# A change to a kernel

A Trainium2 kernel in Tile. Each change is traced through the code before it is run; then its result is given, and at the end why.

## The inputs

From the reference program:

~~~python
D_MODEL = 1024
BATCH = 1
SEQ = 512
DEPTH = 2
CTX_LEN = 256
GRID_W = 64
N_BRANCH = 3
NA_HEADS = 8
NA_DH = 64
NA_KH = 8
NA_KW = 16
MLA_HEADS = 8
MLA_NOPE = 64
MLA_ROPE = 32
MLA_V = 64
MLA_Q_RANK = 384
MLA_KV_RANK = 256
MLA_QBLOCK = 128
LRU_W = 512
LRU_BLOCKS = 8
LRU_BS = LRU_W // LRU_BLOCKS
LRU_C = 8.0
CONV_W = 4
D_FF = 4 * D_MODEL
ROPE_BASE = 10000.0
EPS = 1e-6
NEG = -1e30
NA_WIDTH = NA_HEADS * NA_DH
MLA_WIDTH = MLA_HEADS * MLA_V
MLA_QK = MLA_NOPE + MLA_ROPE
SPLITS = (NA_WIDTH, NA_WIDTH, NA_WIDTH, MLA_Q_RANK, MLA_KV_RANK, MLA_ROPE, LRU_W, LRU_W, N_BRANCH * D_MODEL)
IN_COLS = sum(SPLITS)
kernel_name = "hybrid_na_mla_rglru_prefix_block"
~~~

The reference program's inputs, by name, type and shape:

~~~text
x: float32 [1, 512, 1024]
c: float32 [1, 1024]
ctx: float32 [1, 256, 1024]
c_ctx: float32 [1024]
w_mod: float32 [2, 1024, 6144]
b_mod: float32 [2, 6144]
g_mix: float32 [2, 1024]
g_mlp: float32 [2, 1024]
w_in: float32 [2, 1024, 6304]
na_q_gain: float32 [2, 64]
na_k_gain: float32 [2, 64]
na_rpb: float32 [2, 8, 15, 31]
mla_qa_gain: float32 [2, 384]
w_q_b: float32 [2, 384, 768]
mla_kva_gain: float32 [2, 256]
w_kv_b: float32 [2, 256, 1024]
mla_q_gain: float32 [2, 96]
mla_k_gain: float32 [2, 96]
lru_conv_w: float32 [2, 4, 512]
lru_conv_b: float32 [2, 512]
lru_wa: float32 [2, 2, 8, 64, 64]
lru_ba: float32 [2, 2, 512]
lru_wx: float32 [2, 2, 8, 64, 64]
lru_bx: float32 [2, 2, 512]
lru_lambda: float32 [2, 2, 512]
w_na_o: float32 [2, 512, 1024]
w_mla_o: float32 [2, 512, 1024]
w_lru_o: float32 [2, 512, 1024]
w_o: float32 [2, 1024, 1024]
w_ff1: float32 [2, 1024, 4096]
w_ff2: float32 [2, 4096, 1024]
~~~

## The kernel

This version passes the check below. Parts that the changes do not touch are left out, as marked.

~~~python
import math
from contextlib import ExitStack
import numpy as np
import concourse.bacc as _bacc
import concourse.bass as bass
import concourse.tile as tile
from concourse import mybir
from concourse._compat import with_exitstack
from concourse.bass_utils import run_bass_kernel_spmd
F32 = mybir.dt.float32
F32R = mybir.dt.float32r
BF16 = mybir.dt.bfloat16
I32 = mybir.dt.int32
AF = mybir.ActivationFunctionType
ALU = mybir.AluOpType
AX = mybir.AxisListType.X
D = 1024
LAT = 512
CTX = 256
TOK = LAT + CTX
ROWS = 8
COLS = 64
H = 8
KT = 8
LW = 512
EPS = 1e-6
NEG = -1e30
S_NQ, S_NK, S_NV, S_MQ, S_MKV, S_LU, S_LG, S_G = 0, 512, 1024, 1536, 1920, 2208, 2720, 3232
V_GMIX, V_GMLP, V_BMOD, V_CW, V_CB, V_BA, V_BX, V_LAM = 0, 8, 16, 64, 80, 84, 92, 100
V_QA, V_KVA, V_NAQ, V_NAK, V_MQN, V_MKN = 108, 111, 113, 114, 115, 116
NV = 117
NPG = 46
NRAW = 2
ROPE_PERM = np.concatenate([np.arange(0, 8), np.arange(16, 24), np.arange(8, 16), np.arange(24, 32)])
def _cut(w, c0, m):
    k = w.shape[0]
    return w[:, c0:c0 + m].reshape(k // 128, 128, m).transpose(1, 0, 2)
def _page_shape(key):
    kind = key[0]
    if kind in ("in", "o", "ff1", "ff2", "lru"):
        return 8, 128
    if kind == "tok":
        return key[5], key[3]
    if kind == "qb":
        return key[4], 384
    if kind == "kvb":
        return 2, 512
    if kind == "br":
        return 8, 128
    raise KeyError(kind)
# ... lines 51 to 91 left out
        for half in range(2):
# ... lines 93 to 103 left out
def _offsets(depth):
    off, at = {}, 0
    for k in _all_keys(depth):
        a, b = _page_shape(k)
        off[k] = at
        at += 128 * a * b
    return off, at
def _na_key_tiles(n):
    return {0: [0, 1], 1: [0, 1, 2], 2: [1, 2, 3], 3: [2, 3]}[n]
def _bias_layout():
    col = {}
    at = 0
    for n in range(4):
        col[n] = at
        at += 128 * len(_na_key_tiles(n))
    return col, at
@with_exitstack
def kernel_body(ctx: ExitStack, tc: tile.TileContext, A: dict, order: list, record: bool, tap=None):
    nc = tc.nc
    ctx.enter_context(tc.manual_schedule())
    depth = A["vec"].shape[0]
    woff, _ = _offsets(depth)
    act, dve, pool, pe = nc.scalar, nc.vector, nc.gpsimd, nc.tensor
    if tap is None:
        tap = lambda *a: None
    LA, LOOK = 4, 1
    mark = getattr(tap, "mark", lambda *a: None)
    cst = ctx.enter_context(tc.tile_pool(name="cst", bufs=1))
    sml = ctx.enter_context(tc.tile_pool(name="sml", bufs=2))
    wp = ctx.enter_context(tc.tile_pool(name="wp", bufs=1))
    tp = ctx.enter_context(tc.tile_pool(name="tp", bufs=1))
    psp = ctx.enter_context(tc.tile_pool(name="psp", bufs=1, space=bass.MemoryType.PSUM))
    drp = ctx.enter_context(tc.tile_pool(name="drp", bufs=1, space=bass.MemoryType.DRAM))
    cnt = [0]
    def nm(s):
        cnt[0] += 1
        return f"{s}_{cnt[0]}"
    def pg(name, dt=F32):
        return tp.tile([128, TOK], dt, tag="t", bufs=NPG, name=nm(name))
    def ld(name):
        return tp.tile([128, TOK], F32, tag="ld", bufs=4, name=nm(name))
    def dps(name):
        return psp.tile([128, 1024], F32, tag="D", bufs=2, name=nm(name))
    def aps(name):
        return psp.tile([128, 512], F32, tag="A", bufs=4, name=nm(name))
    def small(name, shape, dt=F32, bufs=2):
        return sml.tile(shape, dt, tag=name, bufs=bufs, name=nm(name))
    class Stream:
        def __init__(self):
            self.nraw = self.nsp = self.nget = 0
            self.mode = "PD"
            self.raw, self.hl = {}, {}
        def load(self, j):
            while self.nraw <= j and self.nraw < len(order):
                k = order[self.nraw]
                a, b = _page_shape(k)
                t = wp.tile([128, 1024], F32, tag="wr", bufs=NRAW, name=nm("wr"))[:, :a * b]
                nc.sync.dma_start(t, A["wst"][woff[k]:woff[k] + 128 * a * b].rearrange("(p n) -> p n", p=128))
                self.raw[self.nraw] = t
                self.nraw += 1
        def split(self, j):
            while self.nsp <= j and self.nsp < len(order):
                self.load(self.nsp)
                t = self.raw.pop(self.nsp)
                a, b = _page_shape(order[self.nsp])
                hi = wp.tile([128, 1024], F32R, tag="wh", bufs=8, name=nm("wh"))[:, :a * b]
                lo = wp.tile([128, 1024], F32R, tag="wh", bufs=8, name=nm("wl"))[:, :a * b]
                mode = self.mode if self.mode != "alt" else ("AP", "PD")[self.nsp % 2]
                if mode[0] == "A":
                    act.activation(hi, t, AF.Copy)
                else:
                    pool.tensor_scalar(hi, t, 1.0, 0.0, op0=ALU.mult, op1=ALU.add)
                if mode[1] == "D":
                    dve.tensor_tensor(out=lo, in0=t, in1=hi, op=ALU.subtract)
                else:
                    pool.tensor_tensor(out=lo, in0=t, in1=hi, op=ALU.subtract)
                self.hl[self.nsp] = (hi.rearrange("p (a b) -> p a b", a=a), lo.rearrange("p (a b) -> p a b", a=a))
                self.nsp += 1
        def get(self, key):
            if record:
                order.append(key)
            assert order[self.nget] == key, (order[self.nget], key)
            self.split(self.nget)
            self.nget += 1
            return self.hl.pop(self.nget - 1)
        def ahead(self):
            if not record:
                self.split(self.nget + LOOK)
                self.load(self.nget + LOOK + 1)
    W = Stream()
    class Background:
        def __init__(self):
            self.q = []
            self.rate = 1.0
            self.credit = 0.0
        def add(self, g, front=False):
            self.q.insert(0, g) if front else self.q.append(g)
            return g
        def step(self):
            self.credit += self.rate
            while self.credit >= 1:
                self.credit -= 1
                while self.q:
                    if next(self.q[0], self) is self:
                        self.q.pop(0)
                    else:
                        break
        def finish(self, g):
            while g in self.q:
                for _ in self.q[0]:
                    pass
                self.q.pop(0)
            for _ in g:
                pass
    bg = Background()
    ident = cst.tile([128, 128], F32, name="ident")
    ones_f = cst.tile([128, 128], F32, name="ones_f")
    dve.memset(ones_f, 1.0)
    ones = cst.tile([128, 128], F32R, name="ones")
    dve.tensor_copy(ones, ones_f)
    junk = cst.tile([128, TOK], BF16, name="junk")
    junk_a = cst.tile([128, 96], BF16, name="junk_a")
    rope = cst.tile([128, 2, 4, 32], F32, name="rope")
    vec = [cst.tile([128, NV], F32, name=f"vec{i}") for i in range(depth)]
    rep = [cst.tile([128, 64], F32, name=f"rep{i}") for i in range(depth)]
    mods = [cst.tile([128, 2, 48], F32, name=f"mods{i}") for i in range(depth)]
    cT = cst.tile([128, 8, 2], F32, name="cT")
    th_d = [drp.tile([24, 128, TOK], F32, name=f"th_d{i}") for i in range(depth)]
    o_d = [drp.tile([8, 128, TOK], F32, name=f"o_d{i}") for i in range(depth)]
    x_d = drp.tile([8, 128, LAT], F32, name="x_d")
    def spread_c():
        sB[:] = [pg("sB") for _ in range(3)]
        for s in range(2):
            ps = dps("sB")
            for j in range(KT):
                pe.matmul(ps[:, 128 * j:128 * j + 128], sT[:, j, s:s + 1].to_broadcast([128, 128]), ident, start=True, stop=True)
            act.activation(sB[s], ps[:, :768], AF.Copy)
            act.activation(sB[2][:, 256 * s:256 * s + 256], ps[:, 768:], AF.Copy)
    wscp = []
    def load_sc(n):
        for _ in range(n):
            j = len(wscp)
            c = min(768, 8192 - 768 * j)
            t = pg("wsc")
            nc.sync.dma_start(t[:, :c], A["wsc"][:, 768 * j:768 * j + c])
            wscp.append(t)
# ... lines 250 to 258 left out
    sT = cst.tile([128, 8, 2], F32, name="sT")
# ... lines 260 to 286 left out
    def mods_gen(i):
        for g in range(5 if i == 0 else 0, 16):
            yield from mod_group(i, g, (0, 1) if i < depth - 1 or g < 6 else (0,))
    mbg = Background()
    def split_sb(src, hi, lo):
        act.activation(hi, src, AF.Copy)
        dve.tensor_tensor(out=lo, in0=src, in1=hi, op=ALU.subtract)
    def split_ps(ps, hi, lo, scale=None, late=None):
        if scale is None:
            act.activation(hi, ps, AF.Copy)
        else:
            act.activation(hi, ps, AF.Copy, scale=scale)
        def low():
            if scale is None:
                dve.tensor_tensor(out=lo, in0=ps, in1=hi, op=ALU.subtract)
            else:
                dve.scalar_tensor_tensor(out=lo, in0=ps, scalar=scale, in1=hi, op0=ALU.mult, op1=ALU.subtract)
        low() if late is None else late.append(low)
    def rsqrt_small(y, ss, n, mul):
        v = small("rs_v", [128, 24])[:, :n]
        t = small("rs_t", [128, 24])[:, :n]
        dve.tensor_scalar(v, ss, mul, EPS, op0=ALU.mult, op1=ALU.add)
        yi = y.bitcast(I32)
        dve.tensor_scalar(yi, v.bitcast(I32), 1, None, op0=ALU.arith_shift_right)
        dve.tensor_scalar(yi, yi, -1, 0x5F3759DF, op0=ALU.mult, op1=ALU.add)
        dve.tensor_scalar(v, v, -0.5, None, op0=ALU.mult)
        for _ in range(3):
            dve.tensor_tensor(out=t, in0=y, in1=y, op=ALU.mult)
            dve.tensor_tensor(out=t, in0=t, in1=v, op=ALU.mult)
            dve.scalar_tensor_tensor(out=y, in0=t, scalar=1.5, in1=y, op0=ALU.add, op1=ALU.mult)
    def bc(ap, n):
        return ap.rearrange("p (t o) -> p t o", o=1).to_broadcast([128, ap.shape[1], n])
    def segs(n):
        return ((0, 512), (512, n)) if n > 512 else ((0, n),)
    def mm_T(ps, wh, wl, hi, lo, sg, kts, at=None):
        for k in range(kts):
            for wt, mv in ((wh, hi), (wh, lo), (wl, hi)):
                for a, b in sg:
                    pe.matmul(ps[:, a:b], wt[:, k, :], mv[k][:, a:b], start=k == 0 and wt is wh and mv is hi,
                              stop=k == kts - 1 and wt is wl)
            if k == at:
                W.ahead()
            bg.step()
            mbg.step()
    def T_tile(key, hi, lo, sg, name):
        wh, wl = W.get(key)
        ps = dps(name)
        mm_T(ps, wh, wl, hi, lo, sg, KT, at=0)
        return ps
    class Norm:
        def __init__(self, i, xs, gcol, sccol, shcol, groups):
            self.i, self.xs, self.groups, self.shcol = i, xs, groups, shcol
            self.cols = (gcol, sccol)
            self.ss = [None] * len(groups)
            self.H, self.L, self.G, self.R, self.sq = [None] * KT, [None] * KT, {}, {}, {}
        def stat(self, k, g, spread=False):
            _, a, b = self.groups[g]
            n = b - a
            sq, hi, lo = pg("sq"), pg("sqh", F32R), pg("sql", F32R)
            act.activation(sq[:, :n], self.xs[k][:, a:b], AF.Square)
            if spread:
                pool.tensor_scalar(hi[:, :n], sq[:, :n], 1.0, 0.0, op0=ALU.mult, op1=ALU.add)
                dve.tensor_tensor(out=lo[:, :n], in0=sq[:, :n], in1=hi[:, :n], op=ALU.subtract)
            else:
                split_sb(sq[:, :n], hi[:, :n], lo[:, :n])
            self.sq[k, g] = (hi, lo)
        def sum(self, k, g):
            _, a, b = self.groups[g]
            n = b - a
            if k == 0:
                self.ss[g] = aps("ss")
            hi, lo = self.sq.pop((k, g))
            for mv in (hi, lo):
                pe.matmul(self.ss[g][:, :n], ones, mv[:, :n], start=k == 0 and mv is hi, stop=k == KT - 1 and mv is lo)
        def rstd(self, g):
            s, a, b = self.groups[g]
            n = b - a
            nt = n // 128
            y = small("rstd", [128, 4])[:, :nt]
            ss = small("ssd", [128, 4])[:, :nt]
            for t in range(nt):
                dve.scalar_tensor_tensor(out=junk[:, :128], in0=self.ss[g][:, 128 * t:128 * t + 128], scalar=1.0, in1=ident,
                                         op0=ALU.mult, op1=ALU.mult, accum_out=ss[:, t:t + 1])
            rsqrt_small(y, ss, nt, 1.0 / D)
            self.R[g] = pg("R")
            pool.tensor_tensor(out=self.R[g][:, :n].rearrange("p (t n) -> p t n", n=128),
                               in0=ident.rearrange("p (t n) -> p t n", t=1).to_broadcast([128, nt, 128]),
                               in1=bc(y, 128), op=ALU.mult)
        def spread(self, g):
            _, a, b = self.groups[g]
            n = b - a
            ps = aps("R")
            pe.matmul(ps[:, :n], ones_f, self.R[g][:, :n], start=True, stop=True)
            act.activation(self.R[g][:, :n], ps[:, :n], AF.Copy)
        def gain(self, g, k0=0, k1=8):
            i, s = self.i, self.groups[g][0]
            if g not in self.G:
                self.G[g] = small("G", [128, 8], bufs=4)
            dve.scalar_tensor_tensor(out=self.G[g][:, k0:k1], in0=mods[i][:, s, self.cols[1] + k0:self.cols[1] + k1], scalar=1.0,
                                     in1=vec[i][:, self.cols[0] + k0:self.cols[0] + k1], op0=ALU.add, op1=ALU.mult)
        def scale_x(self, k, g, eng=dve):
            s, a, b = self.groups[g]
            t = pg("xn")
            eng.tensor_tensor(out=t[:, :b - a], in0=self.xs[k][:, a:b], in1=self.R[g][:, :b - a], op=ALU.mult)
            return t
        def shift(self, k, g, t):
            i = self.i
            s, a, b = self.groups[g]
            pool.tensor_scalar(t[:, :b - a], t[:, :b - a], self.G[g][:, k:k + 1],
                               mods[i][:, s, self.shcol + k:self.shcol + k + 1], op0=ALU.mult, op1=ALU.add)
            if self.H[k] is None:
                self.H[k], self.L[k] = pg("h", F32R), pg("l", F32R)
        def split(self, k, g, t):
            s, a, b = self.groups[g]
            split_sb(t[:, :b - a], self.H[k][:, a:b], self.L[k][:, a:b])
        def finish(self, g, wait):
            self.rstd(g)
            for _ in range(wait):
                yield
            self.spread(g)
            yield
            self.gain(g)
            prev = None
            for k in range(KT):
                t = self.scale_x(k, g)
                self.shift(k, g, t)
                yield
                if prev is not None:
                    self.split(k - 1, g, prev)
                prev = t
            self.split(KT - 1, g, prev)
            yield
    def proj_tok(keys_, hi, lo, toks, N):
        ds_ = []
        for _ in range(2):
            d = dps("pt")
            ds_ += [d[:, 0:512], d[:, 512:1024]]
        ds_ += [aps("pt") for _ in range(toks - 4)]
        kk = 0
        total = sum(_page_shape(k)[0] for k in keys_)
        for key in keys_:
            wh, wl = W.get(key)
            nk = _page_shape(key)[0]
            for k in range(nk):
                for t in range(toks):
                    c = slice(128 * t, 128 * t + 128)
                    o = ds_[t][:, :N]
                    pe.matmul(o, hi[kk][:, c], wh[:, k, :], start=kk == 0, stop=False)
                    pe.matmul(o, hi[kk][:, c], wl[:, k, :], start=False, stop=False)
                    pe.matmul(o, lo[kk][:, c], wh[:, k, :], start=False, stop=kk == total - 1)
                kk += 1
                if k == 0:
                    W.ahead()
                bg.step()
                mbg.step()
        return ds_
    def norm_tail(nr, g, wait):
        yield
        nr.sum(6, g)
        yield
        nr.sum(7, g)
        yield from nr.finish(g, wait)
    bias_col, bias_w = _bias_layout()
    class Softmax:
        def __init__(self, S, sg, P, bias):
            self.S, self.sg, self.P, self.bias = S, sg, P, bias
            self.l2, self.nmx = small("l2", [128, 2], bufs=6), small("nmx", [128, 1], bufs=6)
        def maxima(self):
            if self.bias is not None:
                (c0, w0), (c1, w1) = self.sg
                m2 = small("m2", [128, 2], bufs=6)
                dve.tensor_tensor_reduce(out=self.P[:, :w0], in0=self.S[:, c0:c0 + w0], in1=self.bias, scale=1.0, scalar=-3.0e38,
                                         op0=ALU.add, op1=ALU.max, accum_out=m2[:, 0:1])
                dve.reduce_max(m2[:, 1:2], self.S[:, c1:c1 + w1], axis=AX)
                dve.tensor_scalar(self.nmx, m2[:, 0:1], m2[:, 1:2], -1.0, op0=ALU.max, op1=ALU.mult)
            else:
                (c0, w), = self.sg
                dve.reduce_max(self.nmx, self.S[:, c0:c0 + w], axis=AX, negate=True)
        def exp(self):
            if self.bias is not None:
                (c0, w0), (c1, w1) = self.sg
                act.activation(self.P[:, :w0], self.P[:, :w0], AF.Exp, bias=self.nmx, accum_out=self.l2[:, 0:1])
                act.activation(self.P[:, w0:w0 + w1], self.S[:, c1:c1 + w1], AF.Exp, bias=self.nmx, accum_out=self.l2[:, 1:2])
            else:
                (c0, w), = self.sg
                act.activation(self.P[:, :w], self.S[:, c0:c0 + w], AF.Exp, bias=self.nmx, accum_out=self.l2[:, 0:1])
        def scale(self):
            w = sum(n for _, n in self.sg)
            if self.bias is not None:
                dve.tensor_tensor(out=self.l2[:, 0:1], in0=self.l2[:, 0:1], in1=self.l2[:, 1:2], op=ALU.add)
            rl = small("rl", [128, 1], bufs=6)
            dve.reciprocal(rl, self.l2[:, 0:1])
            pool.tensor_scalar(self.P[:, :w], self.P[:, :w], rl, 1.0, op0=ALU.mult, op1=ALU.mult)
# ... lines 480 to 492 left out
    def v_evac(Vs, t, ps):
        b = 4 * t
        while b < 4 * t + 4:
            e = min(4 * t + 4, (b // 6 + 1) * 6)
            dst = Vs[b // 6][:, 128 * (b % 6):128 * (b % 6) + 128 * (e - b)].rearrange("p (r q d) -> p r q d", q=4, d=64)
            src = ps[:, 64 * (b - 4 * t):64 * (e - 4 * t)].rearrange("p (r q d) -> p r q d", q=2, d=64)
            if e == 4 * t + 4 and b == 4 * t:
                split_ps(src, dst[:, :, 0:4:3, :], dst[:, :, 1:3, :])
            else:
                dve.tensor_copy(dst[:, :, 0:4:3, :], src)
                dve.tensor_tensor(out=dst[:, :, 1:3, :], in0=src, in1=dst[:, :, 0:4:3, :], op=ALU.subtract)
            b = e
    def v_block(Vs, t, h):
        b = 4 * t + h % 4
        return Vs[b // 6][:, 128 * (b % 6):128 * (b % 6) + 128]
    class Pipe:
        def __init__(self, LA, getqk, getv, getbias, geto, fill):
            self.LA, self.getqk, self.getv, self.getbias, self.geto, self.fill = LA, getqk, getv, getbias, geto, fill
            self.pend, self.pv, self.vq, self.soft, self.late = [], {}, [], None, []
        def feed(self, groups):
            for g in groups:
                st = {"g": g}
                for e in range(2):
                    u = (st, e)
                    sm = self.s_step(u)
                    sm.maxima()
                    self.scale()
                    self.fill()
                    self.pop(len(self.pend) >= self.LA, sm)
                    self.pend.append(u)
        def scale(self):
            if self.soft is not None:
                self.soft.scale()
                self.soft = None
        def pop(self, take=True, sm=None):
            if sm is None:
                self.scale()
            u = self.pend.pop(0) if take and self.pend else None
            if u is not None:
                for _ in self.t_step(u):
                    pass
            if sm is not None:
                sm.exp()
                self.soft = sm
            self.flush()
            if u is not None:
                while self.vq:
                    self.v_step(self.vq.pop(0))
                if u[1] == 1:
                    self.vq.append(u[0])
# ... lines 543 to 555 left out
        def flush(self):
            for f in self.late:
                f()
            self.late = []
        def s_step(self, u):
# ... lines 561 to 566 left out
            S = dps("S")
# ... lines 568 to 578 left out
            P = pg("P")
# ... lines 580 to 586 left out
        def t_step(self, u):
            st, e = u
            h, pair, win, union, biased = st["g"]
            P = st.pop(("P", e))
# ... lines 591 to 596 left out
            for p_ in range(len(st["hi"])):
# ... lines 598 to 600 left out
                T = aps("T")
# ... lines 602 to 605 left out
                split_ps(src, st["hi"][p_][:, j0:j0 + m, 128 * e:128 * e + 128],
                         st["lo"][p_][:, j0:j0 + m, 128 * e:128 * e + 128], late=self.late)
                yield
        def v_step(self, st):
            h, pair, win, union, biased = st["g"]
            V = self.getv(h)
# ... lines 612 to 617 left out
            ops = []
            for j, t in enumerate(union):
                who = [e for e in range(2) if t in win[e] + [4, 5]]
                a, b = 128 * who[0], 128 * (who[-1] + 1)
                for part in ("hi", "lo"):
                    ops.append((t, st[part][j // 3][:, j % 3, a:b], c0 + a, c0 + b))
            for i_, (t, mv, a, b) in enumerate(ops):
                pe.matmul(o[:, a:b], v_block(V, t, h), mv, start=i_ == 0, stop=i_ == len(ops) - 1, skip_group_check=True)
            if pair[0] != 0:
                del self.pv[key]
# ... lines 628 to 633 left out
                tmp = pg("ot")
                act.activation(tmp[own, :n], o[oth, :n], AF.Copy)
                dve.tensor_tensor(out=dst[own, d0:d0 + n], in0=o[own, :n], in1=tmp[own, :n], op=ALU.add)
    two = ((0, 0, 512), (1, 512, 768))
    mark("L0 norm1")
    shp = {}
    def load_sh(g, js):
        for j in js:
            shp[g, j] = pg("wsh")
            nc.sync.dma_start(shp[g, j], A["wmod"][0, g, j])
    nrm = Norm(0, x, V_GMIX, 8, 0, two)
    load_sc(2)
    load_sh(0, (3, 0))
    for k in range(KT):
        for g in range(2):
            nrm.stat(k, g, True)
            nrm.sum(k, g)
    for g in range(2):
        nrm.rstd(g)
    spread_c()
    for g in range(2):
        nrm.spread(g)
    xn = {}
    first = [("in", 0, S_LG + 128 * j) for j in range(3)]
    W.mode = "PP"
# ... lines 659 to 661 left out
    W.mode = "PD"
    for k in range(1, KT):
# ... lines 664 to 666 left out
        load_sc(2 if k in (1, 4) else 1)
    load_sc(11 - len(wscp))
    nc.sync.dma_start(rope, A["rope"])
    for i in range(depth):
        nc.sync.dma_start(rep[i], A["rep"][i])
        if i:
            nc.sync.dma_start(vec[i], A["vec"][i])
    pss = [dps("lg"), dps("lg"), None]
    pss[2] = (aps("lg"), aps("lg"))
    shacc = cst.tile([128, 2, 8, 2], F32, name="shacc")
    def scale_mm(k):
        ps = aps("scp")
        for j in range(KT):
            n = 8 * k + j
            pe.matmul(ps[:, 0:2], wscp[n // 6][:, 128 * (n % 6):128 * (n % 6) + 128], sT[:, j, :], start=j == 0, stop=j == KT - 1)
        return ps
    def scale_add(k, ps):
        dve.tensor_tensor(out=mods[0][:, :, 8 + k], in0=ps[:, 0:2], in1=vec[0][:, V_BMOD + 8 + k:V_BMOD + 9 + k].to_broadcast([128, 2]),
                          op=ALU.add)
        for g in range(2):
            nrm.gain(g, k, k + 1)
    def shift_col(k):
        t, tail = shp.pop((k // 3, k % 3)), shp[k // 3, 3]
        for s in range(2):
            dve.scalar_tensor_tensor(out=junk, in0=t, scalar=1.0, in1=sB[s], op0=ALU.mult, op1=ALU.mult,
                                     accum_out=shacc[:, s, k, 0:1])
            dve.scalar_tensor_tensor(out=junk[:, 0:256], in0=tail[:, 256 * (k % 3):256 * (k % 3) + 256], scalar=1.0,
                                     in1=sB[2][:, 256 * s:256 * s + 256], op0=ALU.mult, op1=ALU.mult,
                                     accum_out=shacc[:, s, k, 1:2])
        m = mods[0][:, :, k]
        dve.tensor_tensor(out=m, in0=shacc[:, :, k, 0], in1=shacc[:, :, k, 1], op=ALU.add)
        dve.tensor_tensor(out=m, in0=m, in1=vec[0][:, V_BMOD + k:V_BMOD + 1 + k].to_broadcast([128, 2]), op=ALU.add)
    def first_k(k):
        for (wh, wl), ps in zip(fw, pss):
            for wt, mv in ((wh, nrm.H), (wh, nrm.L), (wl, nrm.H)):
                for c, (a, b) in enumerate(((0, 512), (512, 768))):
                    o = ps[c][:, :b - a] if isinstance(ps, tuple) else ps[:, a:b]
                    pe.matmul(o, wt[:, k, :], mv[k][:, a:b], start=k == 0 and wt is wh and mv is nrm.H,
                              stop=k == KT - 1 and wt is wl)
    scale_add(0, scale_mm(0))
    shift_col(0)
# ... lines 708 to 725 left out
    for i in range(depth):
        last = i == depth - 1
        vc = vec[i]
        nq = LAT if last else TOK
        qt = nq // 128
        sgq, sga = segs(nq), segs(TOK)
        hi, lo = nrm.H, nrm.L
# ... lines 733 to 795 left out
        def lg_out(f, ps):
            gl[f] = pg("gl")
            if isinstance(ps, tuple):
                for (a, b), p_ in zip(sgq, ps):
                    act.activation(gl[f][:, a:b], p_[:, :b - a], AF.Gelu_apprx_tanh)
            else:
                act.activation(gl[f][:, :nq], ps[:, :nq], AF.Gelu_apprx_tanh)
        def lg_tile(f):
            lg_out(f, T_tile(("in", i, S_LG + 128 * f), hi, lo, sgq, "lg"))
# ... lines 805 to 880 left out
        def gate_step(n=1):
            for _ in range(n):
                if gdone[0] < 24 * gq:
                    next(ggen)
                    gdone[0] += 1
        def gate_align():
            while gdone[0] % 8:
                gate_step()
        def gate_tile():
            n = gq - gdone[0] % gq
            for _ in range(n):
                gate_step()
                bg.step()
                mbg.step()
        bg.rate = 0.5 if i == 0 else 1
        mbg.rate = 0.3 if i == 0 else 0
        if i == 0:
            mgen = mbg.add(mods_gen(0))
        bg.q = [g for g in bg.q if g is pend_fin]
# ... lines 900 to 907 left out
        bg.rate = 0.5
# ... lines 909 to 913 left out
        bg.rate = 0.8 if last else 0.6
# ... lines 915 to 922 left out
        mbg.rate = 0.7 if i == 0 else 0
        NA_UNITS = 8 * (4 if last else 6)
        GAFTER = 4
        ustate = [0]
        def na_fill():
            ustate[0] += 1
            want = (24 - GAFTER) * gq
            left = max(want - gdone[0], 0)
            rem = max(NA_UNITS + 3 - ustate[0], 1)
            gate_step((left + rem - 1) // rem)
            bg.step()
        o_na = [None] * 4
        na = {}
        def na_proj(half):
            qk = {}
            for nme, base, toks in (("k", S_NK, 6), ("q", S_NQ, qt)):
# ... lines 939 to 964 left out
        def na_prep(pr):
            qk = na["qk", pr // 2]
            res = []
            for nme, toks in (("q", qt), ("k", 6)):
                a, b = pg(nme + "Th", F32R), pg(nme + "Tl", F32R)
                for c0, c1 in segs(128 * toks):
                    T = aps("qkT")
# ... lines 972 to 979 left out
        def bias_of(h, pair):
            if (h, pair) not in btile:
                btile.clear()
                t = ld("bias")
                a = bias_col[pair[0]]
                nc.sync.dma_start(t[:, :640], A["bias"][i, h, :, a:a + 640])
                btile[h, pair] = t
            return btile[h, pair]
        def na_o(h):
            if o_na[h // 2] is None:
                o_na[h // 2] = pg("o_na")
            return o_na[h // 2]
        def na_qk(h):
            a, b, c, d_ = na["T", h // 2]
            e = h % 2
            return a, b, c, d_, 64 * e, 64 * e + 64
# ... lines 996 to 1024 left out
        W.mode = "PP"
        bg.rate = 1
# ... lines 1027 to 1059 left out
        KR = small("KR", [128, 6, 32], bufs=1)
# ... lines 1061 to 1073 left out
        def m_T(dst, view, kts, toks, gcol):
            for k in range(kts):
                T = dps("mT")
                for t in range(toks):
                    pe.transpose(T[:, 128 * t:128 * t + 128], view[t // 2][:, t % 2, 128 * k:128 * k + 128], ident)
                a, b = pg("mTh", F32R), pg("mTl", F32R)
                split_ps(T[:, :128 * toks], a[:, :128 * toks], b[:, :128 * toks], vc[:, gcol + k:gcol + k + 1])
                dst[0].append(a)
                dst[1].append(b)
                yield
        bg.rate = 4.0 / gq
# ... lines 1085 to 1091 left out
        def mla_proj(half):
            ds_ = proj_tok([("qb", i, half, 0, 2), ("qb", i, half, 2, 1)], mqT[0], mqT[1], qt, 384)
            qp = [pg("qp") for _ in range(qt // 2)]
            ss, r = small("ss24", [128, 24]), small("rr24", [128, 24])
            if qt < 6:
                dve.memset(ss, 1.0)
            for p in range(qt // 2):
                for t in range(2):
                    act.activation(qp[p][:, 384 * t:384 * t + 384], ds_[2 * p + t][:, :384], AF.Copy)
            def squares(pgs, sums, w, n):
                for j in range(n):
                    act.activation(junk_a[:, :w], pgs[j // 8][:, 96 * (j % 8):96 * (j % 8) + w], AF.Square, accum_out=sums[:, j:j + 1])
                    if j % 6 == 5:
                        yield
            if half == 0:
                for _ in squares(qp, ss, 96, 4 * qt):
                    pass
            ds_ = proj_tok([("kvb", i, half)], mkT[0], mkT[1], 6, 512)
            kp = [pg("kp") for _ in range(3)]
            ssk, rk = small("ssk", [128, 24]), small("rk24", [128, 24])
            Vs = [pg("V", F32R) for _ in range(4)]
            for p in (2, 0, 1):
                kv4 = kp[p].rearrange("p (t h d) -> p t h d", t=2, d=96)
                for t in range(2):
# ... lines 1116 to 1121 left out
                    v_evac(Vs, tt, ds_[tt][:, 256:512])
            if half == 0:
                for _ in squares(kp, ssk, 64, 24):
                    pass
            ml["V", half] = Vs
            ml["q", half], ml["k", half] = qp, kp
            def chain():
                eng = pool if half else dve
                if half:
                    yield from squares(qp, ss, 96, 4 * qt)
                rsqrt_small(r, ss, 24, 1.0 / 96)
                yield
                for p in range(qt // 2):
                    v = qp[p].rearrange("p (h d) -> p h d", d=96)
                    eng.tensor_tensor(out=v, in0=v, in1=bc(r[:, 8 * p:8 * p + 8], 96), op=ALU.mult)
                    q4 = qp[p].rearrange("p (t h d) -> p t h d", t=2, d=96)
                    for t in range(2):
                        z = q4[:, t, :, 64:96]
                        if p < 2:
                            tb = rg[0][:, :, 2 * p + t, :]
                            tmp = small("ropet", [128, 2, 4, 32])
                            eng.tensor_tensor(out=tmp[:, 0], in0=z, in1=tb[:, 0:1, :].to_broadcast([128, 4, 32]), op=ALU.mult)
                            for hf in range(2):
                                eng.tensor_tensor(out=tmp[:, 1, :, 16 * hf:16 * hf + 16], in0=z[:, :, 16 - 16 * hf:32 - 16 * hf],
                                                  in1=tb[:, 1:2, 16 * hf:16 * hf + 16].to_broadcast([128, 4, 16]), op=ALU.mult)
                            eng.tensor_tensor(out=z, in0=tmp[:, 0], in1=tmp[:, 1], op=ALU.add)
                        else:
                            eng.tensor_tensor(out=z, in0=z, in1=rep[i][:, 0:32].rearrange("p (a n) -> p a n", a=1).to_broadcast([128, 4, 32]),
                                              op=ALU.mult)
                    yield
                if half:
                    yield from squares(kp, ssk, 64, 24)
                s3 = ssk.rearrange("p (t h) -> p t h", h=4)
                eng.tensor_tensor(out=s3, in0=s3, in1=bc(ssm[:, 12:18], 4), op=ALU.add)
                rsqrt_small(rk, ssk, 24, 1.0 / 96)
                yield
                for p in range(3):
                    kv3 = kp[p].rearrange("p (h d) -> p h d", d=96)
                    eng.tensor_tensor(out=kv3[:, :, :64], in0=kv3[:, :, :64], in1=bc(rk[:, 8 * p:8 * p + 8], 64), op=ALU.mult)
                    kv4 = kp[p].rearrange("p (t h d) -> p t h d", t=2, d=96)
                    for t in range(2):
                        tt = 2 * p + t
                        eng.tensor_tensor(out=kv4[:, t, :, 64:96], in0=KR[:, tt:tt + 1, :].to_broadcast([128, 4, 32]),
                                          in1=bc(rk[:, 4 * tt:4 * tt + 4], 32), op=ALU.mult)
                    yield
            return chain()
        def mla_prep(h):
            res = ml["T", h] = [0, 96]
            for nme, toks in (("q", qt), ("k", 6)):
                pgs = ml[nme, h // 4]
                a, b = pg(nme + "Th", F32R), pg(nme + "Tl", F32R)
                for c0, c1 in segs(128 * toks):
                    T = aps("qkT")
# ... lines 1175 to 1181 left out
        chs = [bg.add(mla_proj(0))]
        bg.rate = 1
        gate_tile()
        chs.append(mla_proj(1))
# ... lines 1186 to 1190 left out
        hi = lo = None
        mark(f"L{i} mla att 0")
        o_mla = [None] * 4
        def mla_o(h):
            if o_mla[h // 2] is None:
                o_mla[h // 2] = pg("o_mla")
            return o_mla[h // 2]
        def mla_fill():
            bg.step()
            mbg.step()
        pipe = Pipe(LA, lambda h: ml["T", h], lambda h: ml["V", h // 4], None, mla_o, mla_fill)
        mbg.rate = 1.5 if last else 1
        mbg.add(chs[1])
        for h in range(8):
            if h == 3:
                mbg.finish(chs[1])
            pg_ = bg.add(mla_prep(h + 1), front=True) if h < 7 else None
            pipe.feed(attn_groups("mla", h, not last))
            if pg_ is not None:
                bg.finish(pg_)
            ml.pop(("T", h))
# ... lines 1212 to 1215 left out
        mark(f"L{i} branches")
        W.mode = "PD"
        y, yh, yl = [None] * 8, [None] * 8, [None] * 8
        th = {}
        steps = [(b, g0, m) for b, g0 in ((0, 0), (1, 16), (2, 8)) for m in range(8)]
        def th_load(s):
            if s < 24 and s not in th:
                b, g0, m = steps[s]
                th[s] = ld("thr")
                nc.sync.dma_start(th[s][:, :nq], th_d[i][g0 + m][:, :nq])
# ... lines 1226 to 1266 left out
        bg.rate = 1
# ... lines 1268 to 1277 left out
        s1 = branch_src(2)
        while 1 not in src:
            bg.step()
        bg.add(s1, front=True)
# ... lines 1282 to 1291 left out
        mark(f"L{i} wo")
        g1h = small("g1h", [128, 2, 8])
        for s in range(1 if last else 2):
            dve.tensor_scalar(g1h[:, s, :], mods[i][:, s, 16:24], 0.5, None, op0=ALU.mult)
        grp = ((0, 0, 256), (0, 256, 512)) if last else two
        nrm2 = Norm(i, x, V_GMLP, 32, 24, grp)
        nf = None
        for g, (s, a, b) in enumerate(grp):
            for m in range(8):
                ps = T_tile(("o", i, m), yh, yl, ((a, b),), "wo")
                dve.scalar_tensor_tensor(out=x[m][:, a:b], in0=ps[:, a:b], scalar=g1h[:, s, m:m + 1], in1=x[m][:, a:b],
                                         op0=ALU.mult, op1=ALU.add)
                nrm2.stat(m, g)
                if m > 1:
                    nrm2.sum(m - 2, g)
            if g == 0:
                nf = bg.add(norm_tail(nrm2, 0, 12), front=True)
        bg.finish(nf)
        yh = yl = None
        tap(f"x1{i}", x, None)
        mark(f"L{i} mlp")
        nf = bg.add(norm_tail(nrm2, 1, 12), front=True)
        h2, l2_ = nrm2.H, nrm2.L
        LEAD = 4 if last else 3
        bg.rate = 2
        if not last:
            spread_c()
            mgen = mbg.add(mods_gen(i + 1))
            mbg.rate = 0.3
        nxt = None if last else Norm(i + 1, x, V_GMIX, 8, 0, two)
        for c in range(4):
            uh, ul, ut = [None] * 8, [None] * 8, [None] * 8
            def ff1(m, sg):
                ps = T_tile(("ff1", i, 8 * c + m), h2, l2_, sg, "f1")
                a, b = sg[0][0], sg[-1][1]
                if uh[m] is None:
                    uh[m], ul[m] = pg("uh", F32R), pg("ul", F32R)
                t = pg("rl")
                act.activation(t[:, a:b], ps[:, a:b], AF.Relu)
                pool.tensor_tensor(out=t[:, a:b], in0=t[:, a:b], in1=t[:, a:b], op=ALU.mult)
                split_sb(t[:, a:b], uh[m][:, a:b], ul[m][:, a:b])
            m0 = 0
            if c == 0:
                for m in range(LEAD):
                    ff1(m, (grp[0][1:],))
                bg.finish(nf)
                bg.rate = 0.5
                for m in range(LEAD):
                    ff1(m, (grp[1][1:],))
                m0 = LEAD
            for m in range(m0, 8):
                ff1(m, sgq)
            if c == 3:
                h2 = l2_ = None
            if c < 3 or last:
                for m in range(8):
                    ps = T_tile(("ff2", i, c, m), uh, ul, sgq, "f2")
                    for s, (a, b) in enumerate(sgq):
                        dve.scalar_tensor_tensor(out=x[m][:, a:b], in0=ps[:, a:b], scalar=mods[i][:, s, 40 + m:41 + m],
                                                 in1=x[m][:, a:b], op0=ALU.mult, op1=ALU.add)
                    if c == 3:
                        nc.sync.dma_start(A["out"][m], x[m][:, :LAT])
                continue
            mbg.finish(mgen)
            sB.clear()
            for g, (s, a, b) in enumerate(two):
                for m in range(8):
                    ps = T_tile(("ff2", i, c, m), uh, ul, ((a, b),), "f2")
                    dve.scalar_tensor_tensor(out=x[m][:, a:b], in0=ps[:, a:b], scalar=mods[i][:, s, 40 + m:41 + m],
                                             in1=x[m][:, a:b], op0=ALU.mult, op1=ALU.add)
                    if g == 0:
                        pool.dma_start(x_d[m], x[m][:, :LAT])
                    nxt.stat(m, g)
                    if m > 1:
                        nxt.sum(m - 2, g)
                if g == 0:
                    bg.rate = 1
                    nf = bg.add(norm_tail(nxt, 0, 12), front=True)
            bg.finish(nf)
            pend_fin = bg.add(norm_tail(nxt, 1, 12), front=True)
        tap(f"x2{i}", x, None)
        nrm = nxt
def _host(a):
    f = np.float32
# ... lines 1376 to 1395 left out
    vec = np.zeros((depth, 128, NV), f)
    rep = np.zeros((depth, 128, 64), f)
    for i in range(depth):
        def put(c, v):
            v = np.asarray(v).reshape(-1, 128).T
            vec[i, :, c:c + v.shape[1]] = v
# ... lines 1402 to 1446 left out
def _declare(nc, host):
    aps = {k: nc.dram_tensor(k, v.shape, F32, kind="ExternalInput").ap() for k, v in host.items()}
    aps["out"] = nc.dram_tensor("out_0_dram", (KT, 128, LAT), F32, kind="ExternalOutput").ap()
    return aps
# ... lines 1451 to 1463 left out
def kernel(**inputs):
    a = {k: np.asarray(v) for k, v in inputs.items()}
    host = _host(a)
    nc = _bacc.Bacc("TRN2", target_bir_lowering=False, num_devices=1)
    build(nc, host)
    r = run_bass_kernel_spmd(nc, [host], core_ids=[0])
    o = np.asarray(r.results[0]["out_0_dram"]).reshape(D, LAT).T
    o = o.reshape(COLS, ROWS, D).transpose(1, 0, 2).reshape(1, LAT, D)
    return np.ascontiguousarray(o)
~~~

## The check

Each version is built for the chip and then run in the instruction-level simulator with its race detector on. The run must end, and the outputs must be finite and agree with the reference within bounds. A version can fail by a data race, a semaphore race, a deadlock, NaN or inf, wrong values, a read of memory that it has not written, or a refusal by the build. The simulator fills memory that was never written with NaN and refuses most reads of bytes that still belong to an earlier tile. Tile gives a tile its slot at its first write; tiles of one tag take their slots in the order in which the code first writes them, while other ready work may be reordered; a deadlock over slots is found when the kernel is built. The race detector takes semaphore waits and drains, with what follows from them, as order. Queue order serves between TensorE's matmuls and transposes, except in the row-tile case below; on another engine it does not order a compute instruction's write after an earlier compute instruction's read, whatever the distance. It also counts as data races, when nothing orders them, two engines on one PSUM bank and 32-partition quadrant, reads included; two matmuls from different row tiles of one tiling mode into one bank and quadrant; and two Pool instructions in which different Q7 cores both read or both write the same 16 partitions, the cores being counted from each operand's start partition. A wait on an engine's compute instruction covers its earlier compute instructions. Most reads of SBUF or PSUM bytes last written under another tensor's name are refused, padding included.

## Change 1, to the kernel above

~~~diff
--- before.py
+++ after.py
@@ -127,6 +127,10 @@
     if tap is None:
         tap = lambda *a: None
     LA, LOOK = 4, 1
+    ALT = ("AP", "PD")
+    WOR, FFR = 0.5, 0.5
+    WOM = ('PD', 'PD')
+    FFM = ('PD', 'PD')
     mark = getattr(tap, "mark", lambda *a: None)
     cst = ctx.enter_context(tc.tile_pool(name="cst", bufs=1))
     sml = ctx.enter_context(tc.tile_pool(name="sml", bufs=2))
@@ -168,7 +172,7 @@
                 a, b = _page_shape(order[self.nsp])
                 hi = wp.tile([128, 1024], F32R, tag="wh", bufs=8, name=nm("wh"))[:, :a * b]
                 lo = wp.tile([128, 1024], F32R, tag="wh", bufs=8, name=nm("wl"))[:, :a * b]
-                mode = self.mode if self.mode != "alt" else ("AP", "PD")[self.nsp % 2]
+                mode = self.mode if self.mode != "alt" else ALT[self.nsp % 2]
                 if mode[0] == "A":
                     act.activation(hi, t, AF.Copy)
                 else:
@@ -322,7 +326,8 @@
         for k in range(kts):
             for wt, mv in ((wh, hi), (wh, lo), (wl, hi)):
                 for a, b in sg:
-                    pe.matmul(ps[:, a:b], wt[:, k, :], mv[k][:, a:b], start=k == 0 and wt is wh and mv is hi,
+                    c = a if len(sg) > 1 else 0
+                    pe.matmul(ps[:, c:c + b - a], wt[:, k, :], mv[k][:, a:b], start=k == 0 and wt is wh and mv is hi,
                               stop=k == kts - 1 and wt is wl)
             if k == at:
                 W.ahead()
@@ -340,7 +345,7 @@
             self.ss = [None] * len(groups)
             self.H, self.L, self.G, self.R, self.sq = [None] * KT, [None] * KT, {}, {}, {}
         def stat(self, k, g, spread=False):
-            _, a, b = self.groups[g]
+            a, b = self.range(g)
             n = b - a
             sq, hi, lo = pg("sq"), pg("sqh", F32R), pg("sql", F32R)
             act.activation(sq[:, :n], self.xs[k][:, a:b], AF.Square)
@@ -351,7 +356,7 @@
                 split_sb(sq[:, :n], hi[:, :n], lo[:, :n])
             self.sq[k, g] = (hi, lo)
         def sum(self, k, g):
-            _, a, b = self.groups[g]
+            a, b = self.range(g)
             n = b - a
             if k == 0:
                 self.ss[g] = aps("ss")
@@ -359,7 +364,7 @@
             for mv in (hi, lo):
                 pe.matmul(self.ss[g][:, :n], ones, mv[:, :n], start=k == 0 and mv is hi, stop=k == KT - 1 and mv is lo)
         def rstd(self, g):
-            s, a, b = self.groups[g]
+            a, b = self.range(g)
             n = b - a
             nt = n // 128
             y = small("rstd", [128, 4])[:, :nt]
@@ -373,31 +378,35 @@
                                in0=ident.rearrange("p (t n) -> p t n", t=1).to_broadcast([128, nt, 128]),
                                in1=bc(y, 128), op=ALU.mult)
         def spread(self, g):
-            _, a, b = self.groups[g]
+            a, b = self.range(g)
             n = b - a
             ps = aps("R")
             pe.matmul(ps[:, :n], ones_f, self.R[g][:, :n], start=True, stop=True)
             act.activation(self.R[g][:, :n], ps[:, :n], AF.Copy)
-        def gain(self, g, k0=0, k1=8):
-            i, s = self.i, self.groups[g][0]
-            if g not in self.G:
-                self.G[g] = small("G", [128, 8], bufs=4)
-            dve.scalar_tensor_tensor(out=self.G[g][:, k0:k1], in0=mods[i][:, s, self.cols[1] + k0:self.cols[1] + k1], scalar=1.0,
-                                     in1=vec[i][:, self.cols[0] + k0:self.cols[0] + k1], op0=ALU.add, op1=ALU.mult)
+        def gain(self, k0=0, k1=8):
+            i = self.i
+            for s in sorted({s for sg in self.groups for s, _, _ in sg}):
+                if s not in self.G:
+                    self.G[s] = small("G", [128, 8], bufs=4)
+                dve.scalar_tensor_tensor(out=self.G[s][:, k0:k1], in0=mods[i][:, s, self.cols[1] + k0:self.cols[1] + k1], scalar=1.0,
+                                         in1=vec[i][:, self.cols[0] + k0:self.cols[0] + k1], op0=ALU.add, op1=ALU.mult)
+        def range(self, g):
+            return self.groups[g][0][1], self.groups[g][-1][2]
         def scale_x(self, k, g, eng=dve):
-            s, a, b = self.groups[g]
+            a, b = self.range(g)
             t = pg("xn")
             eng.tensor_tensor(out=t[:, :b - a], in0=self.xs[k][:, a:b], in1=self.R[g][:, :b - a], op=ALU.mult)
             return t
         def shift(self, k, g, t):
             i = self.i
-            s, a, b = self.groups[g]
-            pool.tensor_scalar(t[:, :b - a], t[:, :b - a], self.G[g][:, k:k + 1],
-                               mods[i][:, s, self.shcol + k:self.shcol + k + 1], op0=ALU.mult, op1=ALU.add)
+            a, b = self.range(g)
+            for s, c, d_ in self.groups[g]:
+                pool.tensor_scalar(t[:, c - a:d_ - a], t[:, c - a:d_ - a], self.G[s][:, k:k + 1],
+                                   mods[i][:, s, self.shcol + k:self.shcol + k + 1], op0=ALU.mult, op1=ALU.add)
             if self.H[k] is None:
                 self.H[k], self.L[k] = pg("h", F32R), pg("l", F32R)
         def split(self, k, g, t):
-            s, a, b = self.groups[g]
+            a, b = self.range(g)
             split_sb(t[:, :b - a], self.H[k][:, a:b], self.L[k][:, a:b])
         def finish(self, g, wait):
             self.rstd(g)
@@ -405,7 +414,8 @@
                 yield
             self.spread(g)
             yield
-            self.gain(g)
+            if not self.G:
+                self.gain()
             prev = None
             for k in range(KT):
                 t = self.scale_x(k, g)
@@ -634,7 +644,8 @@
                 tmp = pg("ot")
                 act.activation(tmp[own, :n], o[oth, :n], AF.Copy)
                 dve.tensor_tensor(out=dst[own, d0:d0 + n], in0=o[own, :n], in1=tmp[own, :n], op=ALU.add)
-    two = ((0, 0, 512), (1, 512, 768))
+    two = (((0, 0, 512),), ((1, 512, 768),))
+    even = (((0, 0, 384),), ((0, 384, 512), (1, 512, 768)))
     mark("L0 norm1")
     shp = {}
     def load_sh(g, js):
@@ -683,8 +694,7 @@
     def scale_add(k, ps):
         dve.tensor_tensor(out=mods[0][:, :, 8 + k], in0=ps[:, 0:2], in1=vec[0][:, V_BMOD + 8 + k:V_BMOD + 9 + k].to_broadcast([128, 2]),
                           op=ALU.add)
-        for g in range(2):
-            nrm.gain(g, k, k + 1)
+        nrm.gain(k, k + 1)
     def shift_col(k):
         t, tail = shp.pop((k // 3, k % 3)), shp[k // 3, 3]
         for s in range(2):
@@ -1103,9 +1113,8 @@
                     act.activation(junk_a[:, :w], pgs[j // 8][:, 96 * (j % 8):96 * (j % 8) + w], AF.Square, accum_out=sums[:, j:j + 1])
                     if j % 6 == 5:
                         yield
-            if half == 0:
-                for _ in squares(qp, ss, 96, 4 * qt):
-                    pass
+            for _ in squares(qp, ss, 96, 4 * qt):
+                pass
             ds_ = proj_tok([("kvb", i, half)], mkT[0], mkT[1], 6, 512)
             kp = [pg("kp") for _ in range(3)]
             ssk, rk = small("ssk", [128, 24]), small("rk24", [128, 24])
@@ -1127,8 +1136,6 @@
             ml["q", half], ml["k", half] = qp, kp
             def chain():
                 eng = pool if half else dve
-                if half:
-                    yield from squares(qp, ss, 96, 4 * qt)
                 rsqrt_small(r, ss, 24, 1.0 / 96)
                 yield
                 for p in range(qt // 2):
@@ -1199,7 +1206,7 @@
             bg.step()
             mbg.step()
         pipe = Pipe(LA, lambda h: ml["T", h], lambda h: ml["V", h // 4], None, mla_o, mla_fill)
-        mbg.rate = 1.5 if last else 1
+        mbg.rate = 0.7
         mbg.add(chs[1])
         for h in range(8):
             if h == 3:
@@ -1293,14 +1300,18 @@
         g1h = small("g1h", [128, 2, 8])
         for s in range(1 if last else 2):
             dve.tensor_scalar(g1h[:, s, :], mods[i][:, s, 16:24], 0.5, None, op0=ALU.mult)
-        grp = ((0, 0, 256), (0, 256, 512)) if last else two
+        grp = (((0, 0, 256),), ((0, 256, 512),)) if last else even
         nrm2 = Norm(i, x, V_GMLP, 32, 24, grp)
         nf = None
-        for g, (s, a, b) in enumerate(grp):
+        for g, parts in enumerate(grp):
+            a, b = parts[0][1], parts[-1][2]
+            W.mode = WOM[g]
+            bg.rate = WOR
             for m in range(8):
                 ps = T_tile(("o", i, m), yh, yl, ((a, b),), "wo")
-                dve.scalar_tensor_tensor(out=x[m][:, a:b], in0=ps[:, a:b], scalar=g1h[:, s, m:m + 1], in1=x[m][:, a:b],
-                                         op0=ALU.mult, op1=ALU.add)
+                for s, p0, p1 in parts:
+                    dve.scalar_tensor_tensor(out=x[m][:, p0:p1], in0=ps[:, p0 - a:p1 - a], scalar=g1h[:, s, m:m + 1],
+                                             in1=x[m][:, p0:p1], op0=ALU.mult, op1=ALU.add)
                 nrm2.stat(m, g)
                 if m > 1:
                     nrm2.sum(m - 2, g)
@@ -1309,6 +1320,7 @@
         bg.finish(nf)
         yh = yl = None
         tap(f"x1{i}", x, None)
+        W.mode = "PD"
         mark(f"L{i} mlp")
         nf = bg.add(norm_tail(nrm2, 1, 12), front=True)
         h2, l2_ = nrm2.H, nrm2.L
@@ -1327,17 +1339,18 @@
                 if uh[m] is None:
                     uh[m], ul[m] = pg("uh", F32R), pg("ul", F32R)
                 t = pg("rl")
-                act.activation(t[:, a:b], ps[:, a:b], AF.Relu)
+                p0 = a if len(sg) > 1 else 0
+                act.activation(t[:, a:b], ps[:, p0:p0 + b - a], AF.Relu)
                 pool.tensor_tensor(out=t[:, a:b], in0=t[:, a:b], in1=t[:, a:b], op=ALU.mult)
                 split_sb(t[:, a:b], uh[m][:, a:b], ul[m][:, a:b])
             m0 = 0
             if c == 0:
                 for m in range(LEAD):
-                    ff1(m, (grp[0][1:],))
+                    ff1(m, (nrm2.range(0),))
                 bg.finish(nf)
                 bg.rate = 0.5
                 for m in range(LEAD):
-                    ff1(m, (grp[1][1:],))
+                    ff1(m, (nrm2.range(1),))
                 m0 = LEAD
             for m in range(m0, 8):
                 ff1(m, sgq)
@@ -1354,21 +1367,25 @@
                 continue
             mbg.finish(mgen)
             sB.clear()
-            for g, (s, a, b) in enumerate(two):
+            for g, parts in enumerate(two):
+                a, b = parts[0][1], parts[-1][2]
+                W.mode = FFM[g]
+                bg.rate = FFR
                 for m in range(8):
                     ps = T_tile(("ff2", i, c, m), uh, ul, ((a, b),), "f2")
-                    dve.scalar_tensor_tensor(out=x[m][:, a:b], in0=ps[:, a:b], scalar=mods[i][:, s, 40 + m:41 + m],
-                                             in1=x[m][:, a:b], op0=ALU.mult, op1=ALU.add)
+                    for s, p0, p1 in parts:
+                        dve.scalar_tensor_tensor(out=x[m][:, p0:p1], in0=ps[:, p0 - a:p1 - a], scalar=mods[i][:, s, 40 + m:41 + m],
+                                                 in1=x[m][:, p0:p1], op0=ALU.mult, op1=ALU.add)
                     if g == 0:
                         pool.dma_start(x_d[m], x[m][:, :LAT])
                     nxt.stat(m, g)
                     if m > 1:
                         nxt.sum(m - 2, g)
                 if g == 0:
-                    bg.rate = 1
                     nf = bg.add(norm_tail(nxt, 0, 12), front=True)
             bg.finish(nf)
             pend_fin = bg.add(norm_tail(nxt, 1, 12), front=True)
+        W.mode = "PD"
         tap(f"x2{i}", x, None)
         nrm = nxt
 def _host(a):
~~~

### Trace

**1. The hunks in order.**
- `ALT`, `WOR`, `FFR`, `WOM`, `FFM`: Python constants. The `"alt"` split mode reads `ALT`.
- `mm_T`: with one segment the PSUM columns become `0:b-a`.
- `Norm`: `groups` becomes a tuple of part lists. New `range(g)`. `G` is keyed by stream `s` instead of group. `shift` loops over parts. `finish` calls `gain()` only if `G` is empty.
- `two` is reshaped and `even` is new: columns 0..384 and 384..768.
- `scale_add` calls `nrm.gain(k, k + 1)` once.
- `mla_proj`: the query squares of half 1 leave `chain` and run at once.
- `mbg.rate` is 0.7 in MLA attention.
- wo: layer 0 uses `even`, with modes and rate set per group. `ps` is read at `p0 - a`.
- `ff1`: reads `ps[:, p0:p0 + b - a]`. `LEAD` tiles use `nrm2.range`.
- Last ff2 of layer 0: same part loop, rate 0.5 for both groups.

**2. Names.** Does a method called `range` hide the builtin in `for t in range(nt)` inside `rstd`? Class scope does not enclose method bodies, so the bare name stays the builtin, and `self.range(g)` is the method. `ALT` is a local of `kernel_body`, assigned before `Stream` is used. `WOM` and `FFM` have two entries and both group lists have two. No fault.

**3. PSUM columns in `mm_T`.** wo, layer 0, g=0: `sg=((0,384),)`, c=0, output `ps[:, 0:384]`, 1536 bytes in bank 0 of the two-bank "D" tile. g=1: a=384, b=768, c=0, output again `ps[:, 0:384]`, moving operand `mv[k][:, 384:768]`. At its own columns 384:768 the output would have crossed byte 2048; the remap keeps it in one bank, as the Trainium skill's PSUM page requires of a matmul output. With two segments, (0,512) and (512,768), c=a and each starts its own bank. `start` is set once per bank at k=0 with the first operand pair.

Does every reader follow the move? The wo reader takes `ps[:, p0 - a:p1 - a]`: for g=1 the parts give 0:128 and 128:384, exactly what was written. Layer 1, g=1: a=256, part (0,256,512), read 0:256. `ff1` with (384,768): p0=0, `ps[:, 0:384]` into `t[:, 384:768]`. With `sgq` of layer 0, sg runs 0..768 and `p0 = a = 0`, so `ps[:, 0:768]`. The split ff2 reads g=1 as `ps[:, 0:256]` for a=512. In the last layer full ff2 and `lg_out` use (0,512), where c=0=a. Calls in `lu_tile` and `branch_tile` are left out, so their segment lists cannot be checked.

**4. Norm over `even`.** Group 1: `range(1)` gives 384, 768, n=384, nt=3. `y` and `ss` are `[128,4]` cut to 3. `self.ss[1]` is an "A" tile of 512 columns, 384 used. `rstd` reads columns 0..384 in three 128-blocks, all written by `sum`. `R[1][:, :384]` is written on Pool, read by the ones matmul into an "A" bank, and copied back. `shift`: part (0,384,512) works on `t[:, 0:128]` with `G[0]`, part (1,512,768) on `t[:, 128:384]` with `G[1]`. The columns are disjoint, and both Pool instructions start at partition 0, so each core keeps its own partitions. `split` writes `H[k][:, 384:768]`. Groups 0 and 1 together fill 0..768 before full-width readers run.

**5. Who writes `G[1]`, and are its inputs ready?** In layer 0's `nrm2`, `gain()` runs in `finish(0)` and now also reads `mods[0][:, 1, 32:40]`, earlier than before. The generator uses streams (0,1) for every group at i=0, and its columns arrive with those of stream 0, which `finish(0)` needed at that point already. Moreover `mbg.finish(chs[1])` at h=3 drains whatever stands before it in the queue. For `nxt`, `mods[1][:, 1, 8:16]` is needed; `mods_gen(1)` covers both streams for g below 6, which with 16 groups of 3 columns means columns 0..17. `mbg.finish(mgen)` precedes that ff2. In layer 1, `nrm2` has only stream 0, so no unwritten stream-1 columns are touched.

Layer 0's first norm fills `G` a column at a time through `scale_add`, for both streams. The set comprehension gives [0,1] for `two`.

**6. Slots of tag "G".** The Norm objects first-write 2, 2, 2 and 1 tiles into 4 slots. The fifth tile belongs to `nxt` and needs the slot of the first norm, whose shifts are all far earlier. The seventh needs a slot of layer 0's `nrm2`, whose last shift precedes the ff1 tiles. No cycle.

**7. Moved squares.** `mla_proj(1)` copies `qp` out of PSUM on ScalarE; the squares then read `qp[j // 8]` for j up to 23 or 15 and write `ss` and `junk_a`. In layer 1 the memset of `ss` is written before them. `rsqrt_small(r, ss, 24, ...)` in `chain` still follows. "ss24" holds two halves in two slots. The removed `yield from` carried no wait of its own; Tile's dependence on `ss` orders ScalarE and VectorE.

**8. Slower `mbg`.** Chain 1 now has 1+3+4+1+3 = 12 yields. At 0.7 over heads 0 to 2, layer 0 has 18 units for 12.6 credits; layer 1 has 12 units for 8.4 credits, so a remainder exists. `mbg.finish(chs[1])` at h=3 completes it before `mla_prep(4)` is queued. The chain creates no pages, only "ropet", "rs_v" and "rs_t" tiles, each used within a step.

**9. Page pressure in wo and ff2.** Could rate 0.5 hold squares too long and exhaust the 46 pages? In g=1 the first tile makes 8 steps, 4 credits, so `sum(6,0)` and `sum(7,0)` have issued before `stat(0,1)`. The tail needs about 25 steps of the 32 credits in the loop, and `bg.finish(nf)` ends any rest. The pages `H` and `L` are created later than at a higher rate, not in greater number, and each stat still creates three. The full total cannot be formed because the pages of `x` are in a left-out part, but it does not grow.

**10. x updates.** In wo g=1 two VectorE instructions write `x[m][:, 384:512]` with `g1h[:, 0]` and `512:768` with `g1h[:, 1]`; layer 0 fills both rows of `g1h`. `stat` reads 384:768 after both. In ff2 g=0 all of 0:512 is updated before the `x_d` store. Each has one PSUM input and one SBUF tensor, legal for VectorE.

**11. Weighing.** No printed line leads to a fault. The riskiest new access is the read of wo and ff1 outputs for columns 384..768 from `ps[:, 0:384]`. It is closed by `c = a if len(sg) > 1 else 0` on the write and `p0 - a` or `p0 = a if len(sg) > 1 else 0` on the reads. What remains is left-out callers of `mm_T`, `two` or `gain`. The forecast is a pass.

Verdict before the run: it passes the check (chance of passing: 87 in 100).

### Result

The version passed the check.

## Why change 1 passed

A near version read memory that it had not written, or went out of bounds:

~~~text
RuntimeError: Attempt to read data for sbuf tensor h_2546_14721 (id: 1954) accessed memory that's potentially conflicting with
  - h_1995_10274 (line 146, id: 1482)
~~~

From that version to this one:

~~~diff
--- before.py
+++ after.py
@@ -1331,5 +1331,5 @@
             mgen = mbg.add(mods_gen(i + 1))
             mbg.rate = 0.3
-        nxt = None if last else Norm(i + 1, x, V_GMIX, 8, 0, even)
+        nxt = None if last else Norm(i + 1, x, V_GMIX, 8, 0, two)
         for c in range(4):
             uh, ul, ut = [None] * 8, [None] * 8, [None] * 8
@@ -1368,5 +1368,5 @@
             mbg.finish(mgen)
             sB.clear()
-            for g, parts in enumerate(even):
+            for g, parts in enumerate(two):
                 a, b = parts[0][1], parts[-1][2]
                 W.mode = FFM[g]
@@ -1377,5 +1377,5 @@
                         dve.scalar_tensor_tensor(out=x[m][:, p0:p1], in0=ps[:, p0 - a:p1 - a], scalar=mods[i][:, s, 40 + m:41 + m],
                                                  in1=x[m][:, p0:p1], op0=ALU.mult, op1=ALU.add)
-                    if g == 1:
+                    if g == 0:
                         pool.dma_start(x_d[m], x[m][:, :LAT])
                     nxt.stat(m, g)
~~~

The easiest break is in the norm that feeds layer 1. Its second half is deliberately left unfinished: `pend_fin = bg.add(norm_tail(nxt, 1, 12), front=True)` runs on as background work inside layer 1, where `bg.q = [g for g in bg.q if g is pend_fin]` keeps it queued. When layer 1 starts, only group 0 is certain, through `bg.finish(nf)`. Layer 1 has `nq = LAT`, so `sgq` is `((0, 512),)`, and `lg_tile` reads `H[k][:, 0:512]`. With `two`, group 0 is `(0, 0, 512)` and covers those columns.

The near version used `even` for `nxt`: group 0 wrote 0..383, and 384..511 waited for `pend_fin`. Its message, a read of `h_2546_14721` meeting bytes of `h_1995_10274`, fits an early layer-1 tile reading those 128 columns while the page still held an older norm's data. The message does not name the reading instruction; an `lg_tile` is likely.

`even` is sound for `nrm2`: the first `LEAD` tiles read only `nrm2.range(0)`, and `bg.finish(nf)` precedes `nrm2.range(1)`. The deciding rule, that most reads of bytes still belonging to an earlier tile are refused, comes from the stated check and the message; the column counts come from the code.

The trace in hindsight. The forecast was right, but the trace never tested the deciding place: who reads `nxt.H` while `pend_fin` is open. Step 4's "fill 0..768 before full-width readers run" is true of `nrm2`, yet quotes no closing line and does not reach `nxt`. Step 11 instead ranks the remapped PSUM columns as riskiest; those were sound.

False: step 8, "Chain 1 now has 1+3+4+1+3 = 12 yields". That is layer 0; in layer 1 `qt // 2` is 2, giving 11, still more than 8.4 credits. For layer 0 the step's own 12.6 credits cover the 12 yields, so its "so a remainder exists" follows only for layer 1. Also false: step 6, "whose last shift precedes the ff1 tiles". Group 1 of `nrm2` uses `G[0]` for its part `(0, 384, 512)`, and its tail runs as background work during the first `LEAD` ff1 tiles; `bg.finish(nf)` still ends it long before layer 1's `nrm2` needs the slot.

Step 5's "16 groups of 3 columns" rests on left-out `mod_group`, and step 3 leaves `lu_tile` and `branch_tile` unseen. The pass settles those callers and the page pressure of step 9 for the simulator; chip not run.

To carry over. When the column split of a norm whose second half finishes in the background is changed, compare the columns of the finished group with what the next layer's first tiles read before that background work is done.
